# A change to a kernel

A Trainium2 kernel in raw Bass. Each change is traced through the code before it is run; then its result is given, and at the end why.

## The inputs

From the reference program:

~~~python
D_MODEL = 1024
BATCH = 1
SEQ = 512
DEPTH = 2
N_MEM = 256
N_MIXERS = 2
N_GLA = (DEPTH + 1) // 2
N_CONV = DEPTH // 2
GLA_HEADS = 4
GLA_DK = 128
GLA_DV = 256
GLA_QK = GLA_HEADS * GLA_DK
GLA_V = GLA_HEADS * GLA_DV
GLA_GATE_RANK = 16
GLA_GATE_NORM = 16.0
GLA_CHUNK = 64
CONV_CH = D_MODEL
CONV_WIDTH = 31
MEM_HEADS = 4
MEM_DH = 128
MEM_W = MEM_HEADS * MEM_DH
D_FF = 2816
ALPHA = (2 * DEPTH) ** 0.25
BETA = (8 * DEPTH) ** -0.25
LN_EPS = 1e-5
RMS_EPS = 1e-6
GLA_IN = 2 * GLA_QK + 2 * GLA_V + GLA_GATE_RANK + MEM_W
GLA_OUT_IN = GLA_V + MEM_W
CONV_IN = 2 * CONV_CH + MEM_W
CONV_OUT_IN = CONV_CH + MEM_W
kernel_name = "hybrid_gla_conformer_deepnorm_memory"
_drawn_inputs = setup_inputs
def setup_inputs(seed: int = 0) -> dict:
    key = jax.random.key(seed)
    ks = jax.random.split(key, 20)
    nrm = lambda k, shape, s: jax.random.normal(k, shape, jnp.float32) * s
    return {
        "x": nrm(ks[0], (BATCH, SEQ, D_MODEL), 1.0),
        "mem": nrm(ks[1], (BATCH, N_MEM, D_MODEL), 1.0),
        "ln_g": 1.0 + nrm(ks[2], (DEPTH, 3, D_MODEL), 0.01),
        "ln_b": nrm(ks[3], (DEPTH, 3, D_MODEL), 0.01),
        "ffn1_w_gu": nrm(ks[4], (DEPTH, D_MODEL, 2 * D_FF), D_MODEL ** -0.5),
        "ffn1_w_down": nrm(ks[5], (DEPTH, D_FF, D_MODEL), BETA * D_FF ** -0.5),
        "ffn2_w_gu": nrm(ks[6], (DEPTH, D_MODEL, 2 * D_FF), D_MODEL ** -0.5),
        "ffn2_w_down": nrm(ks[7], (DEPTH, D_FF, D_MODEL), BETA * D_FF ** -0.5),
        "mem_w_kv": nrm(ks[8], (DEPTH, D_MODEL, 2 * MEM_W), D_MODEL ** -0.5),
        "gla_w_in": nrm(ks[9], (N_GLA, D_MODEL, GLA_IN), D_MODEL ** -0.5),
        "gla_w_gate2": nrm(ks[10], (N_GLA, GLA_GATE_RANK, GLA_QK), GLA_GATE_RANK ** -0.5),
        "gla_b_gate": nrm(ks[11], (N_GLA, GLA_QK), 0.01),
        "gla_g_onorm": 1.0 + nrm(ks[12], (N_GLA, GLA_DV), 0.01),
        "gla_w_out": nrm(ks[13], (N_GLA, GLA_OUT_IN, D_MODEL), BETA * GLA_OUT_IN ** -0.5),
        "conv_w_in": nrm(ks[14], (N_CONV, D_MODEL, CONV_IN), D_MODEL ** -0.5),
        "conv_w_dw": nrm(ks[15], (N_CONV, CONV_WIDTH, CONV_CH), CONV_WIDTH ** -0.5),
        "conv_b_dw": nrm(ks[16], (N_CONV, CONV_CH), 0.01),
        "conv_ln_g": 1.0 + nrm(ks[17], (N_CONV, CONV_CH), 0.01),
        "conv_ln_b": nrm(ks[18], (N_CONV, CONV_CH), 0.01),
        "conv_w_out": nrm(ks[19], (N_CONV, CONV_OUT_IN, D_MODEL), BETA * CONV_OUT_IN ** -0.5),
    }
def setup_inputs(seed=0):
    import zlib
    import numpy as np
    out = dict(_drawn_inputs(seed))
    spreads = {}
    factors = {'gla_w_gate2': 3.108,
     'gla_b_gate': 24.252,
     'gla_g_onorm': 55.629,
     'conv_b_dw': 8.0,
     'conv_ln_g': 53.668,
     'conv_ln_b': 54.165,
     'mem': 3.328,
     'mem_w_kv': 3.24}
    for name, (base, spread) in spreads.items():
        noise = np.random.default_rng([zlib.crc32(name.encode()), seed]).standard_normal(out[name].shape)
        drawn = base * np.exp(spread * noise) if base else spread * noise
        out[name] = __import__('jax').numpy.asarray(drawn.astype(out[name].dtype))
    for name, factor in factors.items():
        out[name] = (out[name] * factor).astype(out[name].dtype)
    return out
~~~

## The kernel

This version passes the check below. Parts that the changes do not touch are left out, as marked.

~~~python
from contextlib import ExitStack
import concourse.bass as bass
from concourse import mybir
ALU = mybir.AluOpType
ACT = mybir.ActivationFunctionType
F32 = mybir.dt.float32
F32R = mybir.dt.float32r
I32 = mybir.dt.int32
AX_X = mybir.AxisListType.X
P = 128
SEQ = 512
D = 1024
DK = D // P
TB = SEQ // P
NMEM = 256
MB = NMEM // P
FF = 2816
FK = FF // P
HEADS = 4
DKH = 128
CHUNK = 64
NCH = SEQ // CHUNK
RANK = 16
WIDTH = 31
PAD = WIDTH - 1
DEPTH = 2
ALPHA = (2 * DEPTH) ** 0.25
LN_EPS = 1e-5
RMS_EPS = 1e-6
GATE_NORM = 16.0
MEM_SCALE = P ** -0.5
GLA_SCALE = DKH ** -0.5
OUT_K = 12
ALIGN = 112
ROW_G, ROW_B = 0, DEPTH * 3 * DK
ROW_BDW = 2 * ROW_B
ROW_CG, ROW_CB = ROW_BDW + DK, ROW_BDW + 2 * DK
ROW_GATE = ROW_BDW + 3 * DK
ROW_ONORM = ROW_GATE + HEADS
ROWS = ROW_ONORM + 2
KV_N = 0
N_FFN = FK + 16
FFN_N = [8, 70, 108, 168]
GLA_N, GLA_OUT_N = 46, 62
CONV_N, CONV_OUT_N = 146, 160
DIAG_N = CONV_N + 10
N_CHUNKS = 206
DOWN_K = [4, 4, 7, 7]
A_K, B_K = 4, 8
PE_C = 6
EARLY = 9
CONV_BLOCK = [0, 1, 2, 3, None, None, 6, 7, 4, 5]
TAP_BLOCK = [0, 2, 4]
GLU_BLOCK = [0, 1, 2, 3, 6, 7, 4, 5]
GLU_EVAC = [2, 4, 6, 8, 14, 16, 18, 20]
LATE = 3
TAPS_K = [8, 8, 7, 7]
PE_TAPS = sum(TAPS_K)
LN_FFN = [0, 2, 3, 6]
LN_GLA_OUT, LN_CONV, LN_CONV_OUT = 1, 4, 5
LN_ROW = {0: 0, 1: 1, 2: 2, 3: 3, 5: 4, 6: 5}
HALVED = [6, 4, 6, 6, DK, 4, 6]
UNIT = [0, 2, 4, 6, 8, 9, 11]
HALF = SEQ // 2
def before(counts):
    return [sum(counts[:i]) for i in range(len(counts))]
Y_BASE = before(HALVED)
ACC_BASE = before([d - 1 for d in HALVED])
HALF_BASE = before([2 * (DK - d) for d in HALVED])
EVEN_BASE = before([6, 8, 6, 6, 0, 8, 6])
DOWN_BANKS = [(6, 7), (0, 1), (2, 3), ((0, 1), (6, 4))]
OUT_BANKS = [(0, 1), (2, 3), ((0, 1, 2, 3), (0, 1, 2, 3))]
FIN_BANK = [7, 6, 4, 7]
ROW_BANK = [(2, 3), (0, 1)]
LAST_ROWS = [(0, 0, 0, 4), (0, 1, 0, 4), (1, 0, 0, 4), (1, 1, 0, 2), (1, 1, 2, 2)]
def half_no(ln, h, d):
    return HALF_BASE[ln] + (DK - HALVED[ln]) * h + d - HALVED[ln]
def half_even(ln, h, d):
    first = HALVED[ln]
    return EVEN_BASE[ln] + first // 2 + (DK - first) * h + (d - first) // (1 + h) + 1
def x_base(ln, h=1):
    return DK * (UNIT[ln] + h + 1)
def tokens(ln, h):
    return slice(0, SEQ) if HALVED[ln] == DK else slice(HALF * h, HALF * h + HALF)
def blocks(ln, h):
    return range(TB) if HALVED[ln] == DK else range(2 * h, 2 * h + 2)
RES_BASE = [0, 8, 24, 32, 40, 40, 56]
RES_PER = {0: 1, 1: 2, 2: 1, 3: 1, 5: 2, 6: 1}
def build(nc, a, out):
    kv_dram = nc.dram_tensor("kv_scratch", (DEPTH, P, 2048), F32, kind="Internal").ap()
# ... lines 91 to 96 stand in the diff
        def views(*specs):
            got = []
            with ExitStack() as part:
                for n, (name, shape, dt) in enumerate(specs):
                    got.append(part.enter_context(nc.sbuf_tensor(name, shape, dt)))
            return got
        def sb(name, shape, dt=F32):
            return ctx.enter_context(nc.sbuf_tensor(name, shape, dt))
        w_tap_hi = sb("w_tap_hi", [P, 2 * WIDTH], F32R)
        w_tap_lo = sb("w_tap_lo", [P, 2 * WIDTH], F32R)
        tiny = sb("tiny", [P, 72])
        prm = sb("prm", [P, ROWS])
        w_dw = sb("w_dw", [P, DK * WIDTH])
        ident = sb("ident", [P, P])
        ones = sb("ones", [P, P])
        small = sb("small", [P, 16])
        exp_last = sb("exp_last", [P, HEADS, NCH])
        align = sb("align", [P, ALIGN])
        xhi = sb("xhi", [P, DK, SEQ], F32R)
        xlo = sb("xlo", [P, DK, SEQ], F32R)
        u = sb("u", [P, DK, SEQ])
        raw = sb("raw", [P, 2, 8, 256])
        whi = sb("whi", [P, 2, 8, 256], F32R)
        wlo = sb("wlo", [P, 2, 8, 256], F32R)
        diag_tmp, = views(("diag_tmp", [P, 8, 2 * P], F32R))
        early_raw, early_hi, early_lo = views(
            ("early_raw", [P, 4, 256], F32), ("early_hi", [P, 4, 256], F32R), ("early_lo", [P, 4, 256], F32R))
        scratch = sb("scratch", [P, 9, SEQ])
        usum, qsum, shift, delta, rstd = (scratch[:, i, :] for i in range(5))
        sq = [scratch[:, 5, :], scratch[:, 6, :]]
        act_out = [scratch[:, 7, :], scratch[:, 8, :]]
        diag_rstd = rstd
        mean_sq, sq_mean, var, rs = tiny[:, 0:8], tiny[:, 8:12], tiny[:, 12:16], tiny[:, 16:20]
        rms_v, rms_r, minus_half = tiny[:, 20:36], tiny[:, 36:52], tiny[:, 52:68]
        row_max, neg_max, row_sum, inv_sum = (small[:, 4 * i:4 * i + 4] for i in range(4))
        xin, mem_in, mem_hi, mem_lo, kv_t, kv_v, rows_in, dw_in = views(
            ("xin", [P, TB, D], F32), ("mem_in", [P, MB, D], F32),
            ("mem_hi", [P, DK, NMEM], F32R), ("mem_lo", [P, DK, NMEM], F32R),
            ("kv_t", [P, DEPTH, HEADS, NMEM], F32), ("kv_v", [P, DEPTH, MB, 512], F32),
            ("rows_in", [ROWS, P], F32), ("dw_in", [WIDTH, D], F32))
        h_hi, h_lo = views(("h_hi", [P, FK, SEQ], F32R), ("h_lo", [P, FK, SEQ], F32R))
        qkv, mo_hi_g, mo_lo_g, qm_g, bk, ke, v_tok = views(
            ("qkv", [P, 16, SEQ], F32), ("mo_hi_g", [P, HEADS, SEQ], F32R), ("mo_lo_g", [P, HEADS, SEQ], F32R),
            ("qm_g", [P, HEADS, SEQ], F32), ("bk", [P, HEADS, SEQ], F32), ("ke", [P, HEADS, SEQ], F32),
            ("v_tok", [P, TB, D], F32))
        _, states, att0 = views(
            ("q_k", [P, 8, SEQ], F32), ("states", [P, 2, 7, 256], F32), ("att0", [P, TB, P], F32))
        a_spare_g, r_late, _, y_lo, y_hi = views(
            ("a_spare_g", [P, 2, 8, 256], F32R), ("r_late", [P, 8, SEQ], F32), ("mo_qm", [P, 12, SEQ], F32),
            ("y_lo", [P, 8, SEQ], F32R), ("y_hi", [P, 8, SEQ], F32R))
        conv_in, _, qm_c, mo_hi_c, mo_lo_c, kv_c, pp_c, c_lo, cin_hi, cin_lo = views(
            ("conv_in", [P, DK, PAD + SEQ], F32), ("align_c", [P, SEQ - DK * PAD % SEQ], F32), ("qm_c", [P, HEADS, SEQ], F32),
            ("mo_hi_c", [P, HEADS, SEQ], F32R), ("mo_lo_c", [P, HEADS, SEQ], F32R),
            ("kv_c", [P, 2048], F32), ("pp_c", [P, 2048], F32), ("c_lo", [P, DK, SEQ], F32R),
            ("cin_hi", [P, 2, PAD + SEQ], F32R), ("cin_lo", [P, 2, PAD + SEQ], F32R))
        _, _, a_spare_c = views(("conv_in2", [P, DK * PAD + SEQ - DK * PAD % SEQ + DK * SEQ], F32), ("mo_qm2", [P, 12 * SEQ], F32),
                                ("a_spare_c", [P, 2, 8, 256], F32R))
        c_hi, = views(("c_hi", [P, DK, SEQ], F32R))
        _, _, b_hi_c, _, b_lo_c = views(("conv_in3", [P, DK, PAD + SEQ], F32), ("align_c3", [P, SEQ - DK * PAD % SEQ], F32),
                                        ("b_hi_c", [P, 8, 256], F32R), ("held_c3", [P, 2 * HEADS * SEQ + 4096 + DK * SEQ], F32R),
                                        ("b_lo_c", [P, 8, 256], F32R))
        out_tok = raw[:, :, :, :].rearrange("p s k n -> p (s k n)").rearrange("p (k b e) -> p k b e", k=DK, b=TB)
        out_pairs = raw[:, :, :, :].rearrange("p s k n -> p (s k n)").rearrange("p (k r) -> p k r", k=DK)
        gain, offset = [delta, act_out[0]], [act_out[1], shift]
        Z_BANK = [6, 7, 5, 4]
        def r_act(k):
            return qm_g[:, k, :] if k < 4 else r_late[:, k, :]
        R_BANK = [(2, 3), (2, 3), (2, 3), (0, 1)]
        att_mask, reset, exp_a, exp_b, gate_t = usum, qsum, shift, delta, rstd
        att = [att0[:, :, :], sq[0].rearrange("p (b i) -> p b i", b=TB)]
        a_t = sq[1][0:2 * RANK, :]
        w_gate2 = act_out[0][0:2 * RANK, :]
        gate_exp = [shift, delta, act_out[1], sq[0]]
# ... lines 170 to 174 left out
        bank = [ctx.enter_context(nc.psum_tensor(f"bank{i}", [P, SEQ], F32)) for i in range(8)]
        spare_hi, spare_lo = xhi[:, :, HALF:SEQ], xlo[:, :, HALF:SEQ]
        def a_spare(ln):
            return a_spare_g if ln == LN_GLA_OUT else a_spare_c
        def mean_at(ln):
            return bank[6][:, :] if HALVED[ln] == DK else bank[5][:, HALF:SEQ]
        rows_loaded, first_loaded, consts, gate_w_loaded = (
            sem(n) for n in ("rows_loaded", "first_loaded", "consts", "gate_w_loaded"))
# ... lines 183 to 189 left out
            sem(n) for n in ("kv_evac", "kv_stored", "kv_loaded", "first_hi", "first_lo"))
        silu_done, mul_done, h_hi_done, h_done = (
            sem(n) for n in ("silu_done", "mul_done", "h_hi_done", "h_done"))
        y_even, y_evac, res_done, u0_ready, u_acc, q_acc, sq_done = (
            sem(n) for n in ("y_even", "y_evac", "res_done", "u0_ready", "u_acc", "q_acc", "sq_done"))
        shift_mm, shift_ready, stats_mm, stat_step, var_ready, rs_ready, rstd_diag, mean_mm, rstd_mm = (
            sem(n) for n in ("shift_mm", "shift_ready", "stats_mm", "stat_step", "var_ready",
                             "rs_ready", "rstd_diag", "mean_mm", "rstd_mm"))
        y_half, u_half, sq_half, q_half = (sem(n) for n in ("y_half", "u_half", "sq_half", "q_half"))
        centred, normed, affine_done, x_hi_ready, x_ready = (
            sem(n) for n in ("centred", "normed", "affine_done", "x_hi_ready", "x_ready"))
        gla_evac, z_mm, gate_act, gate_in, gate_chain, exps, prods = (
            sem(n) for n in ("gla_evac", "z_mm", "gate_act", "gate_in", "gate_chain",
                             "exps", "prods"))
        scores_mm, max_done, neg_max_done, p_exp, inv_done, p_norm, pt_mm, pt_evac, mo_mm, mo_hi_done, mo_done = (
            sem(n) for n in ("scores_mm", "max_done", "neg_max_done", "p_exp", "inv_done", "p_norm",
                             "pt_mm", "pt_evac", "mo_mm", "mo_hi_done", "mo_done"))
        kdt_mm, kdt_evac, att_mm, att_evac, ds_mm, state_done, o_mm, o_read, ss_done = (
            sem(n) for n in ("kdt_mm", "kdt_evac", "att_mm", "att_evac", "ds_mm", "state_done",
                             "o_mm", "o_read", "ss_done"))
        reset_done, att_clear, tap_init = sem("reset_done"), sem("att_clear"), sem("tap_init")
        rms_mm, rms_var, rms_rs, rms_diag, rms_bcast, y_scaled, y_ready, y_hi_done, y_done, gla_masks = (
            sem(n) for n in ("rms_mm", "rms_var", "rms_rs", "rms_diag", "rms_bcast", "y_scaled",
                             "y_ready", "y_hi_done", "y_done", "gla_masks"))
        diag_built, diag_stored = sem("diag_built"), sem("diag_stored")
        diag_loaded = [sem("diag_loaded0"), sem("diag_loaded1")]
        early_loaded, early_hi_done, early_done, early_stored = (
            sem(n) for n in ("early_loaded", "early_hi_done", "early_done", "early_stored"))
        conv_lo_loaded = [sem("conv_lo_loaded0"), sem("conv_lo_loaded1")]
        conv_evac, glu_done, taps_done, conv_pad, tap_split, cin_hi_done, cin_done = (
            sem(n) for n in ("conv_evac", "glu_done", "taps_done", "conv_pad", "tap_split",
                             "cin_hi_done", "cin_done"))
        fin_mm, fin_act, fin_dve, out_stored = (sem(n) for n in ("fin_mm", "fin_act", "fin_dve", "out_stored"))
        gain_loaded, fin_rows, rows_centred = (sem(n) for n in ("gain_loaded", "fin_rows", "rows_centred"))
        dbg_s = sem("dbg_s")
        block = ctx.enter_context(nc.Block())
        @block.sync
        def _(sp):
            def load(n, s, src, free=None):
                if not isinstance(n, int) or n >= 2:
                    if free is None:
                        sp.wait_ge(lo_ready, n - 1)
                    else:
                        sp.wait_ge(hi_ready, free)
                sp.dma_start(raw[:, s, 0:src.shape[1], 0:src.shape[2]], src).then_inc(raw_loaded[s], 16)
            def cols(w, c0, width=256):
                return w[:, :, bass.ds(c0, width)]
            def ffn(f):
                layer, which = divmod(f, 2)
                w_gu = a["ffn1_w_gu" if which == 0 else "ffn2_w_gu"][layer].rearrange("(k p) n -> p k n", p=P)
                w_dn = a["ffn1_w_down" if which == 0 else "ffn2_w_down"][layer].rearrange("(k p) n -> p k n", p=P)
                n0 = FFN_N[f]
                if f == 0:
                    for i in range(FK // 2):
                        load(n0 + 2 * i, 0, cols(w_gu, i * 256))
                        load(n0 + 2 * i + 1, 1, cols(w_gu, i * 256 + FF))
                        if i < 2 * len(TAPS_K):
                            sp.wait_ge(diag_built, i + 1)
                            sp.dma_start(diag_dram[i // 2, i % 2], diag_tmp[:, :, :].bitcast(F32)).then_inc(diag_stored, 16)
                else:
                    def gate_and_up(i):
                        load(n0 + 2 * i, 0, cols(w_gu, i * 256))
                        load(n0 + 2 * i + 1, 1, cols(w_gu, i * 256 + FF))
                    def early_load(e):
                        sp.dma_start(early_raw[:, :, :], cols(w_conv[:, 4 * (f - 1):4 * f, :], e * 256 + 256)).then_inc(early_loaded, 16)
                    def early_store(e):
                        to = lo_dram[bass.ds(e, 1), :, 4 * (f - 1):4 * f, :].rearrange("e p k n -> p (e k) n")
                        sp.dma_start(to, early_lo[:, :, :].bitcast(F32)).then_inc(early_stored, 16)
                    w_conv = a["conv_w_in"][0].rearrange("(k p) n -> p k n", p=P)
                    if f < 3:
                        gate_and_up(0)
                        gate_and_up(1)
                        gate_and_up(2)
# ... lines 263 to 269 stand in the diff
                            sp.wait_ge(early_done, EARLY * (f - 1) + i - 1)
                            early_store(i - 3)
                            early_load(i - 2)
                        sp.wait_ge(early_done, EARLY * f + 1)
                        early_store(EARLY - 1)
                    else:
                        with sp.Fori(0, FK // 2) as i:
                            gate_and_up(i)
                n0 += FK
                with sp.Fori(0, 4) as p:
                    k = 0
                    for c, kc in enumerate(DOWN_K):
                        load(n0 + 4 * p + c, c % 2, cols(w_dn[:, k:k + kc, :], p * 256))
                        k += kc
            def diagonals(g):
                kc = TAPS_K[g]
                sp.wait_ge(w_used, DIAG_N + g - 1)
                for half, to in enumerate((whi, wlo)):
                    sp.dma_start(to[:, g % 2, 0:kc, :].bitcast(F32), diag_dram[g, half, :, 0:kc, :]).then_inc(diag_loaded[g % 2], 16)
            def out_proj(w, n0, free=None):
                w = w.rearrange("(k p) n -> p k n", p=P)
                wa, wb = w[:, B_K:B_K + A_K, :], w[:, 0:B_K, :]
                load(n0, 0, cols(wa, 0), free)
                load(n0 + 1, 1, cols(wa, 256), free)
                if free is not None:
                    diagonals(2)
                    diagonals(3)
                load(n0 + 2, 0, cols(wb, 0))
                load(n0 + 3, 1, cols(wb, 256))
                load(n0 + 4, 0, cols(wa, 512))
                load(n0 + 5, 1, cols(wa, 768))
                load(n0 + 6, 0, cols(wb, 512))
                load(n0 + 7, 1, cols(wb, 768))
            def load_parameters():
                r0 = 0
                for name, rows in (("ln_g", DEPTH * 3 * DK), ("ln_b", DEPTH * 3 * DK), ("conv_b_dw", DK),
                                   ("conv_ln_g", DK), ("conv_ln_b", DK), ("gla_b_gate", HEADS), ("gla_g_onorm", 2)):
                    src = a[name]
                    src = (src.rearrange("l w (k p) -> (l w k) p", p=P) if len(src.shape) == 3
                           else src.rearrange("l (k p) -> (l k) p", p=P))
                    sp.dma_start(rows_in[r0:r0 + rows, :], src).then_inc(rows_loaded, 16)
                    r0 += rows
                sp.dma_start(dw_in[:, :], a["conv_w_dw"][0]).then_inc(rows_loaded, 16)
            mem = a["mem"][0].rearrange("(b p) d -> p b d", p=P)
            w0 = a["mem_w_kv"][0].rearrange("(k p) n -> p k n", p=P)
            for i in range(2):
                half = slice(4 * i, 4 * i + 4)
                sp.dma_start(mem_in[:, :, i * 512:(i + 1) * 512], mem[:, :, i * 512:(i + 1) * 512]).then_inc(mem_loaded[i], 16)
                sp.dma_start(raw[:, 0, half, :], w0[:, half, 0:256]).then_inc(raw_loaded[0] if i else first_loaded, 16)
            x_rows = a["x"][0].rearrange("(b p) d -> p b d", p=P)
            for n in range(1, 8):
                w = a["mem_w_kv"][n // 4].rearrange("(k p) n -> p k n", p=P)
                load(KV_N + n, n % 2, cols(w, n % 4 * 256))
                if n in (5, 6):
                    i = n - 5
                    sp.dma_start(xin[:, :, i * 512:(i + 1) * 512], x_rows[:, :, i * 512:(i + 1) * 512]).then_inc(x_loaded[i], 16)
# ... lines 326 to 331 stand in the diff
            load(n + 2, 0, cols(w[:, 0:4, :], 3072, RANK))
            load(n + 3, 1, cols(w[:, 4:8, :], 3072, RANK))
# ... lines 334 to 340 stand in the diff
                load(n + 4 + 2 * i, 0, cols(w, i * 512))
                load(n + 5 + 2 * i, 1, cols(w, i * 512 + 256))
            out_proj(a["gla_w_out"][0], GLA_OUT_N)
            ffn(1)
            ffn(2)
            w = a["conv_w_in"][0].rearrange("(k p) n -> p k n", p=P)
            n = CONV_N
            def conv_load(j, free=None):
                if CONV_BLOCK[j] is None:
                    load(n + j, j % 2, cols(w, 2 * D + 256 * (j - 4)), free)
                    return
                if free is None:
                    sp.wait_ge(lo_ready, n + j - 1)
                else:
                    sp.wait_ge(hi_ready, free)
                c = CONV_BLOCK[j]
                for g in range(2):
                    sp.dma_start(raw[:, j % 2, :, g * P:(g + 1) * P],
                                 cols(w, g * D + c * P, P)).then_inc(raw_loaded[j % 2], 16)
            for j in range(4):
                conv_load(j)
# ... lines 362 to 368 stand in the diff
            for j in range(3, 10):
                sp.wait_ge(w_used, n + j - 1)
                for g in range(2):
                    col = 2 * D + 256 * (j - 4) + P * g if CONV_BLOCK[j] is None else g * D + CONV_BLOCK[j] * P
                    sp.dma_start(wlo[:, j % 2, :, g * P:(g + 1) * P].bitcast(F32),
                                 lo_dram[col // 256 - 1, :, :, col % 256:col % 256 + P]).then_inc(conv_lo_loaded[j % 2], 16)
                if j < 8:
                    conv_load(j + 2, free=n + j + 1)
            sp.wait_ge(diag_stored, 16 * 2 * len(TAPS_K))
            diagonals(0)
            diagonals(1)
            out_proj(a["conv_w_out"][0], CONV_OUT_N, free=DIAG_N)
            ffn(3)
            sp.wait_ge(h_done, 4 * FK)
            sp.wait_ge(res_done, RES_BASE[LN_FFN[3]] + DK)
            for name, tiles in (("ln_g", gain), ("ln_b", offset)):
                for j in range(2):
                    row = a[name][DEPTH - 1, 2, 512 * j:512 * j + 512]
                    sp.dma_start(tiles[j], row.partition_broadcast(P)).then_inc(gain_loaded, 16)
            to = out[0].rearrange("(b p) d -> p b d", p=P)
            for k in range(DK):
                sp.wait_ge(fin_act, k // 2 + 1)
                sp.dma_start(to[:, 0:2, k * P:(k + 1) * P], out_tok[:, k, 0:2, :]).then_inc(out_stored, 16)
            for n, (j, b, k0, kn) in enumerate(LAST_ROWS):
                c = 512 * j + P * k0
                sp.wait_ge(fin_dve, n + 1)
                sp.dma_start(to[:, 2 + b, c:c + P * kn], out_tok[:, 4 * j + k0:4 * j + k0 + kn, 2 + b, :]).then_inc(out_stored, 16)
            sp.wait_ge(out_stored, 16 * (DK + len(LAST_ROWS)))
        @block.gpsimd
        def _(pool):
            def split_lo(n, s, kc=8, width=256, after_dve=False):
                pool.wait_ge(hi_ready, n + 1)
                if after_dve:
                    pool.wait_ge(lo_ready, n)
                nc.gpsimd.tensor_tensor(wlo[:, s, 0:kc, 0:width], raw[:, s, 0:kc, 0:width],
                                        whi[:, s, 0:kc, 0:width].bitcast(F32), ALU.subtract).then_inc(lo_ready, 1)
            def spare_lo_parts(ln, n0):
                to = a_spare(ln)
                for i in range(2):
                    pool.wait_ge(hi_ready, n0 + 4 + i + 1)
                    pool.wait_ge(lo_ready, n0 + 4 + i)
                    nc.gpsimd.tensor_tensor(to[:, 1, A_K * i:A_K * i + A_K, :], raw[:, i, 0:A_K, :],
                                            to[:, 0, A_K * i:A_K * i + A_K, :].bitcast(F32), ALU.subtract).then_inc(lo_ready, 1)
            def lo_of(base, ks, tok, lo, hi):
                for k in ks:
                    pool.wait_ge(x_hi_ready, base + k + 1)
                    if base:
                        pool.wait_ge(affine_done, base - DK + k + 1)
                    nc.gpsimd.tensor_tensor(lo[:, k, tok], u[:, k, tok], hi[:, k, tok].bitcast(F32),
                                            ALU.subtract).then_inc(x_ready, 1)
            def rsqrt(ln, h):
                part = slice(blocks(ln, h)[0], blocks(ln, h)[-1] + 1)
                pool.wait_ge(var_ready, UNIT[ln] + h + 1)
                nc.gpsimd.tensor_tensor(rs[:, part], var[:, part], minus_half[:, part], ALU.pow).then_inc(rs_ready, 1)
            def norm(ln):
                rsqrt(ln, 0)
                lo_of(x_base(ln, 0), range(DK), tokens(ln, 0), xlo, xhi)
                rsqrt(ln, 1)
                lo_of(x_base(ln, 1), range(DK), tokens(ln, 1), xlo, xhi)
            nc.gpsimd.memset(ones[:, :], 1.0).then_inc(consts, 1)
            nc.gpsimd.memset(ident[:, :], 0.0).then_inc(consts, 1)
            pool.wait_ge(consts, 2)
            nc.gpsimd.affine_select(out=ident[:, :], in_=ident[:, :], compare_op=ALU.not_equal, fill=1.0,
                                    base=0, pattern=[[-1, P]], channel_multiplier=1).then_inc(consts, 1)
            nc.gpsimd.memset(minus_half, -0.5).then_inc(consts, 1)
            lo_of(0, range(DK), slice(0, SEQ), xlo, xhi)
            pool.wait_ge(tap_split, 1)
            nc.gpsimd.tensor_tensor(w_tap_lo[:, :], w_dw[:, PE_C * WIDTH:(PE_C + 2) * WIDTH], w_tap_hi[:, :].bitcast(F32),
                                    ALU.subtract).then_inc(tap_split, 1)
            pool.wait_ge(tap_split, 2)
            for i in range(2 * len(TAPS_K)):
                g, kc = i // 2, TAPS_K[i // 2]
# ... lines 441 to 490 left out
        def _(act):
# ... lines 492 to 504 left out
            def ffn_pair(f, i, nxt):
# ... lines 506 to 508 left out
                for t in range(2):
                    if not isinstance(i, int) or f + i > 0:
                        act.wait_ge(h_done, FK * f + 2 * i)
# ... lines 512 to 516 left out
                for t in range(2):
                    act.wait_ge(mul_done, FK * f + 2 * i + t + 1)
                    nc.scalar.copy(h_hi[:, bass.ds(2 * i + t, 1), :], act_out[t].rearrange("p (a s) -> p a s", a=1)).then_inc(h_hi_done, 1)
# ... lines 520 to 544 left out
            def spare_split_hi(f):
                n = FFN_N[f] + FK + 14
                act.wait_ge(w_used, FFN_N[f] + FK)
                act.wait_ge(raw_loaded[0], 16 * (n // 2 + 1 if f < 3 else n // 2 + 3))
                nc.scalar.copy(spare_hi[:, 0:DOWN_K[2], :], raw[:, 0, 0:DOWN_K[2], :]).then_inc(hi_ready, 1)
            def down_pair(f, p):
                t0 = (FFN_N[f] + FK) // 2 + 2 * p
# ... lines 552 to 608 left out
            def ffn(f):
                ffn_pair(f, 0, True)
                with act.Fori(1, FK // 2 - 1) as i:
                    ffn_pair(f, i, True)
                ffn_pair(f, FK // 2 - 1, False)
                for p in range(4):
                    down_pair(f, p)
                if f < 3:
                    norm(LN_FFN[f], (FFN_N[f] + FK) // 2 + 8)
# ... lines 618 to 703 left out
            def decays(h):
# ... lines 705 to 710 left out
                nc.scalar.activation(exp_last[:, h, :], bk[:, h, CHUNK - 1:SEQ:CHUNK], ACT.Exp,
# ... lines 712 to 787 left out
            def gated(j):
                n, b = GLU_EVAC.index(2 * (j + 1)), 2 * (j % 2)
                act.wait_ge(w_used, CONV_N + j + 1)
                nc.scalar.copy(conv_in[:, GLU_BLOCK[n], PAD:PAD + SEQ], bank[b][:, :]).then_inc(conv_evac, 1)
# ... lines 792 to 860 left out
        def _(dve):
# ... lines 862 to 867 left out
            def ffn_pair(f, i, nxt=True):
                split_lo(FFN_N[f] + 2 * i + 2, 0, 8 if nxt else DOWN_K[0])
                for t in range(2):
                    dve.wait_ge(w_used, FFN_N[f] + 2 * i + 2)
                    dve.wait_ge(silu_done, FK * f + 2 * i + t + 1)
                    nc.vector.tensor_tensor(act_out[t], act_out[t], bank[2 + t][:, :], ALU.mult).then_inc(mul_done, 1)
                split_lo(FFN_N[f] + 2 * i + 3, 1, 8 if nxt else DOWN_K[1])
                for t in range(2):
                    dve.wait_ge(h_hi_done, FK * f + 2 * i + t + 1)
                    nc.vector.tensor_tensor(h_lo[:, bass.ds(2 * i + t, 1), :], act_out[t].rearrange("p (a s) -> p a s", a=1),
                                            h_hi[:, bass.ds(2 * i + t, 1), :].bitcast(F32),
                                            ALU.subtract).then_inc(h_done, 1)
# ... lines 880 to 1078 left out
            def ffn(f):
                ffn_pair(f, 0)
                with dve.Fori(1, FK // 2 - 1) as i:
                    ffn_pair(f, i)
                ffn_pair(f, FK // 2 - 1, False)
                residual_ffn(f, LN_FFN[f], FFN_N[f] + FK)
# ... lines 1085 to 1139 left out
            nc.vector.memset(reset[:, 0:SEQ:CHUNK], 0.0).then_inc(gate_chain, 1)
# ... lines 1141 to 1246 left out
            def glu(n):
                dve.wait_ge(conv_evac, GLU_EVAC[n])
                row = conv_in[:, GLU_BLOCK[n], PAD:PAD + SEQ]
# ... lines 1250 to 1257 left out
            def taps(i, between, lag=0):
                at = {}
                for pos in range(WIDTH + lag):
                    for t, j in ((0, pos), (1, pos - lag)):
# ... lines 1262 to 1264 left out
                        src = conv_in[:, c, j:j + SEQ]
# ... lines 1266 to 1290 left out
            def last_taps():
                for t in range(2):
                    d = PE_C + t
                    dve.wait_ge(tap_init, 2 + t + 1)
                    for j in range(PE_TAPS, WIDTH):
                        if j > PE_TAPS:
                            dve.wait_ge(taps_done, 6 * WIDTH + (WIDTH - PE_TAPS) * t + j - PE_TAPS)
                        nc.vector.scalar_tensor_tensor(out=u[:, d, :], in0=conv_in[:, d, j:j + SEQ],
# ... lines 1299 to 1353 left out
        def _(pe):
# ... lines 1355 to 1377 left out
            def by_halves(s, banks, hi, lo, ready, start):
                for k in range(DK + 1):
                    if k < DK:
                        pe.wait_ge(x_hi_ready, ready + k + 1)
                        for t, b in enumerate(banks):
                            for half in (whi, wlo):
                                nc.tensor.matmul(bank[b][:, :], half[:, s, k, t * P:t * P + P], hi[:, k, 0:SEQ],
# ... lines 1385 to 1453 left out
            def ffn_pair(f, i, between=None):
                n = FFN_N[f] + 2 * i
                if not isinstance(i, int):
                    pe.wait_ge(silu_done, FK * f + 2 * i)
# ... lines 1458 to 1463 left out
                if not isinstance(i, int):
                    pe.wait_ge(mul_done, FK * f + 2 * i)
                chunk(n + 1, 1, (2, 3))
            def down_pair(f, p):
                ln, n = LN_FFN[f], FFN_N[f] + FK + 4 * p
                k0 = 0
                for c, kc in enumerate(DOWN_K):
                    pe.wait_ge(lo_ready, n + c + 1)
                    if p == 0:
                        pe.wait_ge(h_done, FK * f + k0 + kc)
                    if c == 0 and p == 1:
                        pe.wait_ge(silu_done, FK * (f + 1))
                    elif c == 0 and p == 2:
                        pe.wait_ge(mul_done, FK * (f + 1))
                    for t in range(2):
                        for k in range(k0, k0 + kc):
                            last = mm3(bank[DOWN_BANKS[p][t]][:, :], c % 2, k - k0, t, h_hi[:, k, :], h_lo[:, k, :],
                                       k == 0, k == FK - 1)
# ... lines 1482 to 1486 left out
            def down_halves(f):
                ln, n = LN_FFN[f], FFN_N[f] + FK + 12
                def part(h, c):
# ... lines 1490 to 1494 left out
                    for t in range(2):
                        for k in range(k0, k0 + DOWN_K[c]):
                            last = mm3_half(h, bank[DOWN_BANKS[3][h][t]], w_hi, w_lo, k - k0, t, h_hi, h_lo, k, k == 0,
                                            k == FK - 1)
# ... lines 1499 to 1515 left out
            def ffn(f, between=None):
                ffn_pair(f, 0, between)
                with pe.Fori(1, FK // 2) as i:
# ... lines 1519 to 1554 left out
                            pe.wait_ge(y_half, half_no(ln, 0, 5 + 2 * p) + 1)
                        for t in range(2):
                            to = bank[OUT_BANKS[2][h][2 * p + t]]
                            for k in range(A_K):
                                mm3_half(h, to, spare[:, 0, A_K * p:A_K * p + A_K], spare[:, 1, A_K * p:A_K * p + A_K], k, t,
                                         mo_hi, mo_lo, k, h == 0 and k == 0, False)
                            for k in range(B_K):
                                last = mm3_half(h, to, whi[:, p], wlo[:, p], k, t, y_h, y_l, k, False, k == B_K - 1)
                            if h == 0 or t == 0:
                                last.then_inc(y_even, 1)
                            else:
                                last.then_inc(w_used, 1 if p else 3)
                            if h == 1 and p == 0:
                                if t == 0:
                                    sums(ln, 0)
                                else:
                                    spread_rstd(ln, 0)
            def scores(m, h):
                g = HEADS * m + h
                kt = kv_of[m][:, 0:1024].rearrange("p (h m) -> p h m", h=HEADS)
                pe.wait_ge(kv_loaded, 16 * (m + 1))
                if g:
                    pe.wait_ge(p_exp, 4 * g)
                for b in range(TB):
                    last = nc.tensor.matmul(bank[4 + b // 2][:, (b % 2) * 256:(b % 2) * 256 + 256],
                                            qm_of[m][:, h, b * P:(b + 1) * P], kt[:, h, :], start=True, stop=True)
                    if b % 2:
                        last.then_inc(scores_mm, 1)
            def transposes(m, h):
                g = HEADS * m + h
                probs = pp_of[m][:, 0:1024].rearrange("p (b m) -> p b m", b=TB)
                pe.wait_ge(p_norm, 4 * g + 4)
                if g:
                    pe.wait_ge(pt_evac, 2 * g)
                    pe.wait_ge(mo_done, g)
                for j in range(MB):
                    for b in range(TB):
                        last = nc.tensor.transpose(bank[6 + j][:, b * P:(b + 1) * P],
                                                   probs[:, b, j * P:(j + 1) * P], ident[:, :])
                    last.then_inc(pt_mm, 1)
            def outputs(m, h):
                g = HEADS * m + h
                v = kv_of[m][:, 1024:2048].rearrange("p (b e) -> p b e", b=MB)
                probs_t = pp_of[m][:, 1024:2048].rearrange("p (b s) -> p b s", b=MB)
                pe.wait_ge(pt_evac, 2 * g + 2)
                for j in range(MB):
                    last = nc.tensor.matmul(bank[7][:, :], v[:, j, h * P:(h + 1) * P], probs_t[:, j, :],
                                            start=(j == 0), stop=(j == MB - 1))
                last.then_inc(mo_mm, 1)
            def keep_busy(count):
                for _ in range(count):
                    nc.tensor.matmul(bank[0][:, 0:P], ones[:, :], ones[:, :], start=True, stop=True)
            pe.wait_ge(consts, 1)
            keep_busy(10)
            pe.wait_ge(consts, 3)
            for k in range(DK):
                if k == 4:
                    keep_busy(3)
                if k % 4 == 0:
                    pe.wait_ge(mem_loaded[k // 4], 16)
                if k >= 4:
                    pe.wait_ge(mem_ready, k - 3)
                for b in range(MB):
                    last = nc.tensor.transpose(bank[4 + k % 4][:, b * P:(b + 1) * P], mem_in[:, b, k * P:(k + 1) * P], ident[:, :])
                last.then_inc(tr_done, 1)
            def x_part(k0):
                pe.wait_ge(x_loaded[k0 // 4], 16)
                for k in range(k0, k0 + 4):
                    if k < 4:
                        pe.wait_ge(mem_ready, k + 5)
                    else:
                        pe.wait_ge(tr_evac, k - 3)
                    for b in range(TB):
# ... lines 1628 to 1634 stand in the diff
                for k in range(DK):
                    last = nc.tensor.transpose(bank[5][:, k * WIDTH:(k + 1) * WIDTH], dw_in[:, k * P:(k + 1) * P],
                                               ident[0:WIDTH, 0:WIDTH])
                last.then_inc(tr_done, 1)
            keep_busy(2)
            for n in range(8):
                if n:
                    pe.wait_ge(lo_ready, n + 1)
                if n >= 2:
                    pe.wait_ge(kv_evac, 2 * (n - 1))
                if n % 4 < 2:
                    for k in range(DK):
                        if n == 0:
                            pe.wait_ge(mem_ready, k + 1)
                            if k < 4 and k % 2 == 0:
                                pe.wait_ge(first_lo, k // 2 + 1)
                            elif k == 4:
                                pe.wait_ge(lo_ready, 1)
                        for t in range(2):
                            last = mm3(bank[2 * (n % 2) + t][:, 0:NMEM], n % 2, k, t, mem_hi[:, k, :], mem_lo[:, k, :], k == 0, k == DK - 1)
                else:
                    for j in range(MB):
                        to, rows = bank[2 * (n % 2) + j][:, 0:256], slice(j * P, (j + 1) * P)
                        for k in range(DK):
                            nc.tensor.matmul(to, mem_hi[:, k, rows], whi[:, n % 2, k, :], start=(k == 0), stop=False)
                            nc.tensor.matmul(to, mem_hi[:, k, rows], wlo[:, n % 2, k, :], start=False, stop=False)
                            last = nc.tensor.matmul(to, mem_lo[:, k, rows], whi[:, n % 2, k, :], start=False, stop=(k == DK - 1))
                last.then_inc(w_used, 1)
                if n in (4, 5):
                    x_part(4 * (n - 4))
                if n == 6:
                    parameters()
            def values_read():
                pe.wait_ge(kv_evac, 16)
            pe.wait_ge(kv_evac, 14)
            ffn(0, values_read)
            n0 = GLA_N
            def gate(h):
                nc.tensor.matmul(bank[Z_BANK[h]][:, :], w_gate2[:, h * P:(h + 1) * P], a_t, start=True, stop=True).then_inc(z_mm, 1)
            def qkv_chunk(j):
                pe.wait_ge(gla_evac, (2, 4)[j] if j < 2 else 5 + 2 * (j - 1))
                if j < 4:
                    chunk(n0 + 4 + j, j % 2, (2 * (j % 2), 2 * (j % 2) + 1))
                else:
                    values(j)
            def values(j):
                pe.wait_ge(lo_ready, n0 + 4 + j + 1)
                for b in range(TB):
                    to = bank[2 * (j % 2) + b // 2][:, (b % 2) * 256:(b % 2) * 256 + 256]
                    tok = slice(b * P, (b + 1) * P)
                    for k in range(DK):
                        nc.tensor.matmul(to, xhi[:, k, tok], whi[:, j % 2, k, :], start=(k == 0), stop=False, skip_group_check=True)
                        nc.tensor.matmul(to, xhi[:, k, tok], wlo[:, j % 2, k, :], start=False, stop=False, skip_group_check=True)
                        last = nc.tensor.matmul(to, xlo[:, k, tok], whi[:, j % 2, k, :], start=False, stop=(k == DK - 1),
                                                skip_group_check=True)
                last.then_inc(w_used, 1)
            def gates_of_r(first, count):
                for i in range(first, first + count):
                    j, k = divmod(i, DK)
                    if k == 0:
                        pe.wait_ge(lo_ready, n0 + 12 + j + 1)
                        if j < 3:
                            pe.wait_ge(gla_evac, 21 + 2 * j)
                        else:
                            pe.wait_ge(o_read, 16)
                    for t in range(2):
                        last = mm3(bank[R_BANK[j][t]][:, :], j % 2, k, t, xhi[:, k, :], xlo[:, k, :], k == 0, k == DK - 1)
                    if k == DK - 1:
                        last.then_inc(w_used, 1)
            def low_rank():
                for s in range(2):
                    pe.wait_ge(lo_ready, n0 + 2 + s + 1)
                    for k in range(4):
# ... lines 1708 to 1816 left out
            def diag_chunk(g, between=None):
# ... lines 1818 to 1821 left out
                for j in range(TAPS_K[g]):
                    tap = sum(TAPS_K[:g]) + j
                    for t in range(2):
                        last = mm3(bank[2 + t][:, :], g % 2, j, t, cin_hi[:, t, tap:tap + SEQ], cin_lo[:, t, tap:tap + SEQ],
# ... lines 1826 to 1908 left out
def kernel(**inputs):
# ... lines 1910 to 1915 left out
    for name in _INS:
        x = _np.ascontiguousarray(inputs[name])
        arrays[f"in_{name}_dram"] = x
        aps[name] = nc.dram_tensor(f"in_{name}_dram", x.shape, _mybir.dt.from_np(x.dtype), kind="ExternalInput").ap()
    out = nc.dram_tensor("out_0_dram", (1, SEQ, D), _mybir.dt.float32, kind="ExternalOutput").ap()
# ... lines 1921 to 1923 left out
~~~

## The check

Each version is built for the chip and then run in the instruction-level simulator with its race detector on. The run must end, and the outputs must be finite and agree with the reference within bounds. A version can fail by a data race, a semaphore race, a deadlock, NaN or inf, wrong values, a read of memory that it has not written, or a refusal by the build. The simulator fills memory that was never written with NaN and refuses most reads of bytes that still belong to an earlier tile.

## Change 1, to the kernel above

~~~diff
--- before.py
+++ after.py
@@ -91,6 +91,7 @@
     diag_dram = nc.dram_tensor("diag_scratch", (len(TAPS_K), 2, P, 8, 2 * P), F32, kind="Internal").ap()
     lo_dram = nc.dram_tensor("lo_scratch", (EARLY, P, 8, 256), F32, kind="Internal").ap()
     dbg = nc.dram_tensor("dbg", (4, 2, P, DK * SEQ), F32, kind="Internal").ap()
+    dbgh = nc.dram_tensor("dbgh", (2, P, FK * SEQ), F32, kind="Internal").ap()
     with ExitStack() as ctx:
         def sem(name):
             return ctx.enter_context(nc.semaphore(name))
@@ -263,7 +264,7 @@
                         sp.wait_ge(x_ready, x_base((LN_GLA_OUT, LN_FFN[1])[f - 1]) + DK)
                         sp.dma_start(dbg[f, 0], xhi[:, :, :].bitcast(F32).rearrange("p k s -> p (k s)")).then_inc(dbg_s, 16)
                         sp.dma_start(dbg[f, 1], xlo[:, :, :].bitcast(F32).rearrange("p k s -> p (k s)")).then_inc(dbg_s, 16)
-                        sp.wait_ge(dbg_s, 16 * (2 * f + 2))
+                        sp.wait_ge(dbg_s, 16 * (2 * f + 4))
                         early_load(0)
                         with sp.Fori(3, FK // 2) as i:
                             gate_and_up(i)
@@ -326,6 +327,10 @@
             load_parameters()
             ffn(0)
             w = a["gla_w_in"][0].rearrange("(k p) n -> p k n", p=P)
+            sp.wait_ge(h_done, FK)
+            sp.dma_start(dbgh[0], h_hi[:, :, :].bitcast(F32).rearrange("p k s -> p (k s)")).then_inc(dbg_s, 16)
+            sp.dma_start(dbgh[1], h_lo[:, :, :].bitcast(F32).rearrange("p k s -> p (k s)")).then_inc(dbg_s, 16)
+            sp.wait_ge(dbg_s, 32)
             n = GLA_N
             load(n, 0, cols(w, 3088))
             load(n + 1, 1, cols(w, 3344))
@@ -334,7 +339,7 @@
             sp.wait_ge(x_ready, x_base(LN_FFN[0]) + DK)
             sp.dma_start(dbg[0, 0], xhi[:, :, :].bitcast(F32).rearrange("p k s -> p (k s)")).then_inc(dbg_s, 16)
             sp.dma_start(dbg[0, 1], xlo[:, :, :].bitcast(F32).rearrange("p k s -> p (k s)")).then_inc(dbg_s, 16)
-            sp.wait_ge(dbg_s, 16 * 2)
+            sp.wait_ge(dbg_s, 16 * 4)
             sp.wait_ge(kv_stored, 64)
             sp.dma_start(kv_of[0], kv_dram[0]).then_inc(kv_loaded, 16)
             with sp.Fori(0, 6) as i:
@@ -362,7 +367,7 @@
             sp.wait_ge(x_ready, x_base(LN_FFN[2]) + DK)
             sp.dma_start(dbg[3, 0], xhi[:, :, :].bitcast(F32).rearrange("p k s -> p (k s)")).then_inc(dbg_s, 16)
             sp.dma_start(dbg[3, 1], xlo[:, :, :].bitcast(F32).rearrange("p k s -> p (k s)")).then_inc(dbg_s, 16)
-            sp.wait_ge(dbg_s, 16 * 8)
+            sp.wait_ge(dbg_s, 16 * 10)
             sp.dma_start(kv_of[1], kv_dram[1]).then_inc(kv_loaded, 16)
             sp.wait_ge(early_stored, 16 * (2 * EARLY + 1))
             conv_load(4)
@@ -1628,7 +1633,7 @@
                         last = nc.tensor.transpose(bank[4 + k % 4][:, b * P:(b + 1) * P], xin[:, b, k * P:(k + 1) * P], ident[:, :])
                     last.then_inc(tr_done, 1)
             def parameters():
-                pe.wait_ge(rows_loaded, 16 * 8)
+                pe.wait_ge(rows_loaded, 16 * 10)
                 pe.wait_ge(tr_evac, 5)
                 nc.tensor.transpose(bank[4][:, 0:ROWS], rows_in[:, :], ident[0:ROWS, 0:ROWS]).then_inc(tr_done, 1)
                 pe.wait_ge(tr_evac, 6)
~~~

### Trace

1. Hunks in order.
   - Hunk 1 adds DRAM tensor `dbgh`, shape (2, P, FK * SEQ), F32.
   - Hunk 2, inside `ffn(f)` on sync for f = 1 and 2, moves the `dbg_s` threshold from `16 * (2 * f + 2)` to `16 * (2 * f + 4)`.
   - Hunk 3, on sync after `ffn(0)`, adds a wait `h_done >= FK`, two DMAs from `h_hi` and `h_lo` into `dbgh`, each adding 16 to `dbg_s`, and a wait for 32.
   - Hunk 4 moves the next `dbg_s` threshold from `16 * 2` to `16 * 4`.
   - Hunk 5 moves the last one from `16 * 8` to `16 * 10`.
   - Hunk 6, on the tensor queue in `parameters()`, moves the threshold on `rows_loaded` from `16 * 8` to `16 * 10`.

2. Hunk 1 and the operands of hunk 3. Does the shape match? `h_hi` is `[P, FK, SEQ]`, FK = 2816 / 128 = 22, so a row holds 22 * 512 = 11264 elements. The `rearrange("p k s -> p (k s)")` gives [128, 11264], and `dbgh[0]` is [128, 11264]. The F32R tile is bitcast to F32 and the target is F32, so there is no cast on this sync-issued DMA. The source is SBUF and the target DRAM, and 128 partitions lead both sides. `dbgh` takes no SBUF. The operands are legal.

3. The `dbg_s` counts over the run. Sync issues them in this order:
   - Two `dbgh` DMAs bring the count to 32, and the wait is 32.
   - Two `dbg[0]` DMAs bring it to 64, and the wait is `16 * 4` = 64.
   - For f = 1, two more bring it to 96, and the wait is 16 * 6 = 96.
   - For f = 2 it is 128, and the wait is 16 * 8 = 128.
   - The two `dbg[3]` DMAs bring it to 160, and the wait is `16 * 10` = 160.

   Each threshold equals everything issued so far. The Trainium skill's DMA page says that only the full increment means that all data has landed, and that DMAs in flight on one semaphore can fill each other's count. Here both members of each pair are waited for together, with nothing later in flight, so the sum is exact. Hunks 2, 4 and 5 are consistent with hunk 3.

4. Hunk 3's reads. Who writes those bytes before the read? `ffn_pair` on the scalar queue writes `h_hi` for blocks 2i + t, and the vector queue writes `h_lo` after `h_hi_done`, incrementing `h_done` once a block. Trips i = 0 to 10 with t = 0, 1 give 22 increments. `h_done >= 22` therefore covers the 22nd `h_lo` write, and that write follows the matching `h_hi_done`. All 22 blocks of both tiles are written before the DMAs go out.

5. Can anything overwrite those bytes during the two DMAs? `views(...)` closes its stack, so `qkv`, `states`, `att0` and others lie over `h_hi` and `h_lo`. GLA chunk writes into `qkv` need chunk `GLA_N` and later, and `load(n, 0, cols(w, 3088))` is issued by sync only after `sp.wait_ge(dbg_s, 32)`, so those are held back. Any clearing writes tied to `att_clear` stand on left-out lines, so their order against the new reads cannot be read from the print. It remains open, and matters only if the run gets that far.

6. Hunk 6: how much does `rows_loaded` receive? In `load_parameters()` the tuple has `ln_g`, `ln_b`, `conv_b_dw`, `conv_ln_g`, `conv_ln_b`, `gla_b_gate` and `gla_g_onorm`. That is seven trips, each ending in `.then_inc(rows_loaded, 16)`: 16, 32, ..., 112. After the loop, `dw_in` adds the eighth: 128. The function is called once, right before `ffn(0)`. The rows add up as a check: 48 + 48 + 8 + 8 + 8 + 4 + 2 = 126 = ROWS, so no row DMA is missing from the tuple.

7. The question is whether another increment can lift it to 160. No other printed line increments `rows_loaded`. Left-out lines could in principle hold one, but the old threshold of 128 equals exactly the eight DMAs that fill `rows_in` and `dw_in`. Two further DMAs on the same semaphore, in flight with these eight, would have let 128 be reached before all eight landed, the very mixing of counts that the skill's DMA page warns about, and the previous version passed with the race detector on. The diff adds no DMA on `rows_loaded`. The semaphore stops at 128, and `pe.wait_ge(rows_loaded, 16 * 10)` needs 160.

8. Where the tensor queue stops. The loop `for n in range(8)` runs n = 0 to 5 with `x_part(0)` at 4 and `x_part(4)` at 5. At n = 6 the matmuls finish, `last.then_inc(w_used, 1)` brings `w_used` to 7, then `if n == 6: parameters()` executes the wait. It comes first in `parameters()`, before either transpose, so nothing after it issues on that queue: not the two transposes, not n = 7, not `ffn(0)`.

9. Does another queue rescue it? The transposes of `rows_in` and `dw_in` are the printed source of `prm` and `w_dw`. In `ffn(0)` sync issues loads and then, for i = 0, `sp.wait_ge(diag_built, 1)`. On the pool queue the split into `w_tap_lo` and the diagonals behind it stand after `tap_split`, which splits `w_dw` data. Those cannot advance without the blocked transposes. Independently, `load` for later chunks waits on `lo_ready`, whose splits need weight slots that the tensor queue frees by `w_used`, and that stands at 7. No queue increments `rows_loaded` any further. The sync queue never reaches the DMAs of hunk 3, since `h_done` cannot reach 22 without `ffn(0)` matmuls.

10. Weighing. The new reads of `h_hi` and `h_lo` leave one open question over aliasing clears in unseen lines, but they are never reached. The `rows_loaded` wait is met first, on every schedule: 128 available, 160 demanded, and all later tensor work sits behind it. The forecast is a hang on the tensor queue in `parameters()`, with the other queues backing up behind it.

Verdict before the run: it deadlocks (chance of passing: 2 in 100).

### Result

The version deadlocked.

~~~text
DeadlockException: Deadlock detected!
simulate(): machine quiescent with 20 timeline(s) still parked — deadlock:
  core 0 I-1126: parked on SemWait { wait: SyncWait { sync_type: semaphore, id: 113, ant_name: Some("tr_done"), wait_mode: sem_ge_imm, wait_value: Some(17), wait_reg: None }, receive_overhead_ns: 8 }
  core 0 I-2784: parked on SemWait { wait: SyncWait { sync_type: semaphore, id: 110, ant_name: Some("hi_ready"), wait_mode: sem_ge_imm, wait_value: Some(10), wait_reg: None }, receive_overhead_ns: 11 }
  core 0 I-5727: parked on SemWait { wait: SyncWait { sync_type: semaphore, id: 100, ant_name: Some("rows_loaded"), wait_mode: sem_ge_imm, wait_value: Some(160), wait_reg: None }, receive_overhead_ns: 12 }
  core 0 I-666: parked on SemWait { wait: SyncWait { sync_type: semaphore, id: 205, ant_name: Some("tap_split"), wait_mode: sem_ge_imm, wait_value: Some(1), wait_reg: None }, receive_overhead_ns: 35 }
[cut]
~~~

## Trying a fix

Step 7 found it: `I-5727` waits for `rows_loaded` 160, which hunk 6 asks, against 128 supplied; the printed rest, cut afterwards, is backlog. Restore `16 * 8`. Step 5's open point likely also needs ordering: the tensor queue, as last reader of `h_hi` and `h_lo`, should await both dumps.

~~~diff
--- before.py
+++ after.py
@@ -1492,4 +1492,6 @@
             def down_halves(f):
                 ln, n = LN_FFN[f], FFN_N[f] + FK + 12
+                if f == 0:
+                    pe.wait_ge(dbg_s, 32)
                 def part(h, c):
                     k0 = sum(DOWN_K[:c])
@@ -1634,5 +1636,5 @@
                     last.then_inc(tr_done, 1)
             def parameters():
-                pe.wait_ge(rows_loaded, 16 * 10)
+                pe.wait_ge(rows_loaded, 16 * 8)
                 pe.wait_ge(tr_evac, 5)
                 nc.tensor.transpose(bank[4][:, 0:ROWS], rows_in[:, :], ident[0:ROWS, 0:ROWS]).then_inc(tr_done, 1)
~~~

Eight DMAs supply exactly 128, so `parameters()` proceeds. The `dbg_s` wait puts writers that follow the last down matmuls behind both dumps; later increments follow the sync queue's own wait for 32. Its risk is a cycle: sync must finish its last loads first, which need `lo_ready` through the second chunk of the last four, likely independent of `down_halves`. A hidden alias writer with another order could still race. Chance of passing: 82 in 100.

The patched version passed the check.

The run confirms that `rows_loaded` reaches 128 and that the wait on `dbg_s` in `down_halves` closes no cycle; the patched version was not run on a chip. Restoring `16 * 8` cures the deadlock and keeps both dumps. The second wait guesses at left-out writers and is more order than the deadlock needs. It holds the tensor queue's work in `down_halves` back until both dumps have landed.

## Why change 1 failed

The rule is arithmetic on the printed increments: a wait above the sum of all that its semaphore can receive never ends. Before the change the threshold equalled what the parameter loads deliver, so the wait meant that both `rows_in` and `dw_in` had landed. A chip would hang as well: the Trainium skill's page on debugging hangs lists unsatisfiable semaphore waits as a usual cause. Not run there.

The trace in hindsight. The forecast was right, and steps 6 to 8 decided it. The sums in step 3 and the 126 rows in step 6 hold on a recount. The "two transposes" of step 8 are one of `rows_in` and eight of `dw_in`, with two increments in all.

Step 7 reasoned about left-out increments, and the message settles that none had lifted the count to the threshold. Step 9 leaned on the unprinted writers of `prm` and `w_dw`; the parked `tap_split` fits it.

Step 5's doubt about aliased clears was not reached in the failing run. The patched version passed the race detector, but with an added wait that orders the tensor queue's last reads behind the dumps, so its pass alone does not show whether the clears were ordered without that wait.

To carry over. When a change raises the threshold of a semaphore wait, add up every increment that semaphore can receive without that wait having passed; raising it above that sum leaves the queue parked for ever.
